# A change to a kernel

A Trainium2 kernel in raw Bass. Each change is traced through the code before it is run; then its result is given, and at the end why.

## The inputs

From the reference program:

~~~python
D_MODEL = 1024
BATCH = 1
SEQ = 256
DEPTH = 2
HEAD_DIM = 64
N_HEADS_GDN = 6
N_HEADS_DSW = 6
N_HEADS_SB = 4
D_GDN = N_HEADS_GDN * HEAD_DIM
D_DSW = N_HEADS_DSW * HEAD_DIM
D_SB = N_HEADS_SB * HEAD_DIM
D_MIX = D_GDN + D_DSW + D_SB
CONV_WIDTH = 4
GDN_CHUNK = 64
DSW_CONFIGS = ((128, 1), (512, 4), (2048, 16))
SB_BLOCK = 128
D_FF = 2816
N_EXPERTS = 8
TOP_K = 2
MOE_D_FF = 3584
PLE_DIM = 256
N_DENSE = (DEPTH + 1) // 2
N_MOE = DEPTH // 2
RMS_EPS = 1e-6
IN_SPLITS = (D_GDN,) * 4 + (N_HEADS_GDN,) * 2 + (D_DSW,) * 3 + (D_SB,) * 3
D_IN = 4 * D_GDN + 2 * N_HEADS_GDN + 3 * D_DSW + 3 * D_SB
kernel_name = 'hybrid_gdn_dilated_stickbreaking_moe'
F32 = jnp.float32
_drawn_inputs = setup_inputs
def setup_inputs(seed: int = 0) -> dict:
    key = jax.random.key(seed)
    ks = jax.random.split(key, 24)
    def nrm(k, shape, scale):
        return scale * jax.random.normal(k, shape, F32)
    dt = jnp.exp(jax.random.uniform(ks[6], (DEPTH, N_HEADS_GDN), F32, math.log(1e-3), math.log(1e-1)))
    return {
        'x': nrm(ks[0], (BATCH, SEQ, D_MODEL), 1.0),
        'p': nrm(ks[1], (DEPTH, BATCH, SEQ, PLE_DIM), 1.0),
        'attn_norm_w': 1.0 + nrm(ks[2], (DEPTH, D_MODEL), 0.02),
        'w_in': nrm(ks[3], (DEPTH, D_MODEL, D_IN), D_MODEL ** -0.5),
        'conv_w': nrm(ks[4], (DEPTH, CONV_WIDTH, 3 * D_GDN), CONV_WIDTH ** -0.5),
        'a_log': jnp.log(jax.random.uniform(ks[5], (DEPTH, N_HEADS_GDN), F32, 1.0, 16.0)),
        'dt_bias': dt + jnp.log(-jnp.expm1(-dt)),
        'gdn_norm_w': 1.0 + nrm(ks[7], (DEPTH, HEAD_DIM), 0.02),
        'dsw_norm_w': 1.0 + nrm(ks[8], (DEPTH, HEAD_DIM), 0.02),
        'sb_norm_w': 1.0 + nrm(ks[9], (DEPTH, HEAD_DIM), 0.02),
        'w_out': nrm(ks[10], (DEPTH, D_MIX, D_MODEL), D_MIX ** -0.5),
        'ffn_norm_w': 1.0 + nrm(ks[11], (DEPTH, D_MODEL), 0.02),
        'ffn_w1': nrm(ks[12], (N_DENSE, D_MODEL, D_FF), D_MODEL ** -0.5),
        'ffn_w3': nrm(ks[13], (N_DENSE, D_MODEL, D_FF), D_MODEL ** -0.5),
        'ffn_w2': nrm(ks[14], (N_DENSE, D_FF, D_MODEL), D_FF ** -0.5),
        'router_w': nrm(ks[15], (N_MOE, D_MODEL, N_EXPERTS), D_MODEL ** -0.5),
        'moe_w1': nrm(ks[16], (N_MOE, N_EXPERTS, D_MODEL, MOE_D_FF), D_MODEL ** -0.5),
        'moe_w3': nrm(ks[17], (N_MOE, N_EXPERTS, D_MODEL, MOE_D_FF), D_MODEL ** -0.5),
        'moe_w2': nrm(ks[18], (N_MOE, N_EXPERTS, MOE_D_FF, D_MODEL), MOE_D_FF ** -0.5),
        'ple_proj': nrm(ks[19], (DEPTH, PLE_DIM, D_MODEL), PLE_DIM ** -0.5),
        'ple_norm_w': 1.0 + nrm(ks[20], (DEPTH, D_MODEL), 0.02),
        'ple_gate': nrm(ks[21], (DEPTH, D_MODEL, D_MODEL), D_MODEL ** -0.5),
        'final_norm_w': 1.0 + nrm(ks[22], (D_MODEL,), 0.02),
    }
def setup_inputs(seed=0):
    import zlib
    import numpy as np
    out = dict(_drawn_inputs(seed))
    spreads = {}
    factors = {'gdn_norm_w': 18.714,
     'dsw_norm_w': 8.245,
     'sb_norm_w': 9.881,
     'ple_norm_w': 200.0,
     'final_norm_w': 22.621,
     'ffn_norm_w': 4.719}
    for name, (base, spread) in spreads.items():
        noise = np.random.default_rng([zlib.crc32(name.encode()), seed]).standard_normal(out[name].shape)
        drawn = base * np.exp(spread * noise) if base else spread * noise
        out[name] = jnp.asarray(drawn.astype(out[name].dtype))
    for name, factor in factors.items():
        out[name] = (out[name] * factor).astype(out[name].dtype)
    return out
~~~

## The kernel

This version passes the check below. Parts that the changes do not touch are left out, as marked.

~~~python
from contextlib import ExitStack
import numpy as np
import concourse.bass as bass
from concourse import mybir
ALU = mybir.AluOpType
ACT = mybir.ActivationFunctionType
F32 = mybir.dt.float32
F32R = mybir.dt.float32r
I32 = mybir.dt.int32
AX_X = mybir.AxisListType.X
P = 128
T, D = 256, 1024
NB = T // P
KC = D // P
# ... lines 15 to 63 left out
        before = self.last.get(bank)
# ... lines 65 to 78 left out
    for c, bank in banks:
        t.add(("T", occ, c), bank, "av")
EARLY, LATE = (0, 1), (2, 3)
# ... lines 82 to 88 left out
def mixer_tiles(t, L):
# ... lines 90 to 93 left out
    turn_tiles(t, 3 * L, [(c, (4, 5, 6, 7)[c]) for c in EARLY + LATE] if L == 0 else [(c, c) for c in LATE])
# ... lines 95 to 145 left out
    for m in range(2):
        for b in range(NB):
            t.add(("WO", L, b, m), 4 + 2 * m + b, "v")
        for c in (EARLY, LATE)[m]:
            t.add(("T", 3 * L + 1, c), c, "av")
def ple_tiles(t, L):
    for m in range(2):
        for b in range(NB):
            t.add(("PP", L, b, m), 2 * m + b, "")
        turn_tiles(t, 3 * L + 2, [(c, 4 + c) for c in (EARLY, LATE)[m]])
# ... lines 156 to 184 left out
        for m, b, bank in ((0, 0, 2), (0, 1, 6), (1, 0, 7), (1, 1, 3)):
# ... lines 186 to 212 left out
            tile["before"], tile["back"] = t.last[tile["bank"]], 1
# ... lines 214 to 228 left out
    for L in range(DEPTH):
# ... lines 230 to 264 left out
    before, signals = len(order), early[0]
# ... lines 266 to 273 left out
    after = order[before:]
    turns = order[:before]
    return dict(before=[key for key in turns if key[0] != "SCRATCH"], turns=turns, each=each, after=after, last=last,
                until=until, turn=turn,
                per_signal=per_signal)
# ... lines 279 to 332 left out
def build(nc, x, stream, experts, columns, rows, final_w, consts, out):
# ... lines 334 to 336 left out
    in_round, after = plan["turns"] + plan["each"], plan["turns"] + plan["after"]
# ... lines 338 to 342 left out
    with ExitStack() as ctx:
        def sb(name, shape, dt=F32):
            return ctx.enter_context(nc.sbuf_tensor(name, shape, dt))
        def sem(name):
            return ctx.enter_context(nc.semaphore(name))
        ps = ctx.enter_context(nc.psum_tensor("ps", [P, 8, 512], F32))
# ... lines 349 to 358 left out
        hn = sb("hn", [P, NB, D])
# ... lines 360 to 380 left out
        sizes = dict(xc=CQ * (T + 3) + 1, qkv=CQ * T, att=CA * T, z=NB * DG, dva=NB * HW * (HD + 1), sva=NB * DS,
                     dec=1536, mt=1536, xt=1536, xi=1536, ab=24, em=30, lnp=12, beta=12, g=12, gc=18, xa=12,
# ... lines 383 to 398 left out
        rrow = hn[:, 0, 0:T]
# ... lines 400 to 410 left out
        dec, mt, xt, xi = area("dec"), area("mt"), area("xt"), area("xi")
# ... lines 412 to 417 left out
        o = hn
# ... lines 419 to 434 left out
        osq = (attn[:, KC * T + 768:KC * T + 1536], area("dec", 0, NB * DG), attn[:, KC * T + 1536:KC * T + 2048])
# ... lines 436 to 480 left out
        xg = hn[:, 0, :]
        nil = part(place["mt"][0], D)
        row_gate = part(R0 + 200 + 256, NB * TOPK)
        f0 = place["dec"][0]
# ... lines 485 to 488 left out
        s_cst, s_blank = sem("constants_landed"), sem("zero_square_ready")
        s_fw = sem("final_weight_landed")
        s_land = [sem(f"weights_landed_{i}") for i in range(RING)]
        s_fill = sem("psum_filled")
# ... lines 493 to 531 left out
        def bank(key, start=0, width=512):
            return ps[:, tiles.at[key]["bank"], start:start + width]
# ... lines 534 to 668 left out
        def _(pool):
# ... lines 670 to 710 left out
            def mixers(L):
# ... lines 712 to 727 left out
                for g in range(GS):
                    pool.wait_ge(s_dexp, GS * L + g + 1)
                    d = dec[:, GW * g:GW * g + GW].rearrange("p (s i) -> p s i", s=3)
# ... lines 731 to 799 left out
            pool.dma_start(x_rows.rearrange("(b p) c -> p b c", p=P), hn[:, :, :]).then_inc(s_xrow, 16)
# ... lines 801 to 823 left out
        def _(act):
            st = Count(s_astep)
            split = Split(split_upper)
            def squares_of(occ, m, items=None):
                for b in range(NB):
                    residual_ready(act, occ, b, m, items)
                    nc.scalar.activation(hn[:, b, 512 * m:512 * m + 512], h[:, b, 512 * m:512 * m + 512], ACT.Square,
                                         accum_out=area("rs", 64 + 2 * m + b, 1)).then_inc(s_sumsq, 1)
            def turned_residual(occ, which, items=None):
                if occ == 0:
                    act.wait_ge(s_cols, 16)
                for c in which:
                    key = ("T", occ, c)
                    filled(act, key, items)
                    for k in (2 * c, 2 * c + 1):
                        ins = nc.scalar.activation(xh[:, T * k:T * k + T], bank(key, T * (k % 2), T), ACT.Copy,
                                                   scale=col(COL_NORM(occ) + k))
                    ins.then_inc(s_free["a"], 1)
# ... lines 842 to 858 left out
            def mixers(L):
                if L == 0:
                    turned_residual(0, EARLY)
                    split.behind(("T", 0, 3), most=1)
                    turned_residual(0, LATE)
# ... lines 864 to 866 left out
                else:
                    squares_of(3, 1)
                    turned_residual(3, LATE)
# ... lines 870 to 896 left out
                for g in range(GS):
                    drained(act, ("R", L, g), "v")
                    d = dec[:, GW * g:GW * g + GW]
# ... lines 900 to 1002 left out
                turned_residual(3 * L + 1, EARLY)
                squares_of(3 * L + 1, 1)
                turned_residual(3 * L + 1, LATE)
                if L == 0:
                    split.behind(("WO", L, 1, 1))
            def ple(L, items=None):
                occ = 3 * L + 2
                squares_of(occ, 0, items)
                turned_residual(occ, EARLY, items)
                squares_of(occ, 1, items)
                turned_residual(occ, LATE, items)
                split.behind(("PP", L, 1, 1), items)
                act.wait_ge(s_rstd, occ + 1)
                for m in range(2):
# ... lines 1017 to 1023 left out
                    if m == 0:
                        split.behind(key, items)
                        squares_of(occ + 1, 0)
                        if L == 0:
                            turned_residual(3, EARLY)
# ... lines 1029 to 1043 left out
            for b in range(NB):
                nc.scalar.activation(hn[:, b, :], h[:, b, :], ACT.Copy, scale=area("rstd", b, 1)).then_inc(s_hn, 1)
# ... lines 1046 to 1116 left out
        def _(dve):
# ... lines 1118 to 1125 left out
            def turned_residual(occ, which, items=None):
                for c in which:
                    key = ("T", occ, c)
                    drained(dve, key, "a", items)
                    for k in (2 * c, 2 * c + 1):
                        ins = nc.vector.scalar_tensor_tensor(out=xl[:, T * k:T * k + T], in0=bank(key, T * (k % 2), T),
                                                             scalar=col(COL_NORM(occ) + k),
                                                             in1=xh[:, T * k:T * k + T].bitcast(F32), op0=ALU.mult,
                                                             op1=ALU.subtract)
                    ins.then_inc(s_free["v"], 1)
# ... lines 1136 to 1167 left out
            def decays(L):
# ... lines 1169 to 1176 left out
                for g in range(GS):
                    filled(dve, ("R", L, g))
                    for k, b, at in group_heads(g):
                        ins = nc.vector.tensor_scalar(dec[:, system_at(k, b)],
# ... lines 1181 to 1213 left out
            def keys_with_keys(L):
# ... lines 1215 to 1217 left out
                for g in range(GS):
                    filled(dve, ("KK", L, g))
                    dve.wait_ge(s_dec, GS * L + g + 1)
                    for k, b, at in group_heads(g):
                        ins = nc.vector.scalar_tensor_tensor(out=mt[:, system_at(k, b)], in0=bank(("KK", L, g), at, P),
                                                             scalar=area("beta", b * HG + k, 1),
                                                             in1=dec[:, system_at(k, b)], op0=ALU.mult, op1=ALU.mult)
                    ins.then_inc(s_free["v"], 1)
            def queries_with_keys(L):
                for g in range(GS):
                    filled(dve, ("QK", L, g))
                    drained(dve, ("KK", L, g), "v")
                    d = dec[:, GW * g:GW * g + GW]
# ... lines 1231 to 1288 left out
                        nc.vector.tensor_tensor(es(L, k), es(L, k), cc("earlier"), ALU.mult).then_inc(s_sps, 1)
# ... lines 1290 to 1297 left out
                    nc.vector.scalar_tensor_tensor(out=zs(k), in0=zs(k), scalar=1.0, in1=cc("earlier"),
                                                   op0=ALU.min, op1=ALU.mult).then_inc(s_aT, 1)
# ... lines 1300 to 1380 left out
                    vb = heads(v[:, b, :], count)
                    ins = nc.vector.tensor_tensor(vb, vb, per_head(area("rs", start + b * count, count), count), ALU.mult)
                    if n == 1:
                        if b:
                            ins.then_inc(s_o, 1)
                    else:
                        ins.then_inc(st.sem, st.up())
                if n != 1:
                    step()
                    v = v.rearrange("p b (h e) -> p b h e", h=count)
                    nc.vector.tensor_tensor(v, v, head_weight(L, 1 if n == 0 else 2), ALU.mult).then_inc(s_o, 1)
            def turned_output(L, c):
                first, count, _ = OUT_TILES[c]
                drained(dve, ("OT", L, c), "a")
                at = slice(T * first, T * first + T * count)
                nc.vector.tensor_tensor(xl[:, at], bank(("OT", L, c), 0, T * count), xh[:, at].bitcast(F32),
                                        ALU.subtract).then_inc(s_free["v"], 1)
            def add_to_residual(key, b, m, it=None):
                filled(dve, key, it)
                v = h[:, b, 512 * m:512 * m + 512]
                nc.vector.tensor_tensor(v, v, bank(key), ALU.add).then_inc(s_free["v"], 1)
            def mixers(L):
                if L:
                    residual_ready(dve, 3 * L, 1, 1, None)
                nc.vector.memset(xc[:, :, 0:3], 0.0).then_inc(st.sem, st.up())
                step()
                if L == 0:
                    turned_residual(0, EARLY)
                    split.behind(("T", 0, 3), most=1)
                turned_residual(3 * L, LATE)
                split.behind(("T", 3 * L, 3))
                gates(L)
                split.behind(("J", L, 1, 0))
                for t in range(3):
                    convolved(L, t)
                    split.behind(("I", L, t))
                decays(L)
                squares_of_qk(L)
                split.behind(("I", L, 3))
                split.behind(("I", L, 4))
                key_factors(L)
                split.behind(("I", L, 5))
                keys_with_keys(L)
                convolved(L, 3)
                split.behind(("I", L, 6))
                convolved(L, 4)
                queries_with_keys(L)
                split.behind(("I", L, 7))
                late_channels(L, 7)
                split.behind(("I", L, 8))
                decayed_keys(L)
                late_channels(L, 8)
                late_channels(L, 9)
                split.behind(("I", L, 9))
                biased_scores(L)
                split.ahead(2)
                delta(L)
                output_heads(L)
                for m in range(2):
                    for b in range(NB):
                        add_to_residual(("WO", L, b, m), b, m)
                    if m == 0:
                        split.behind(("WO", L, 1, m))
                    turned_residual(3 * L + 1, (EARLY, LATE)[m])
                if L == 0:
                    split.behind(("WO", L, 1, 1))
            def ple(L, items=None):
                turned_residual(3 * L + 2, EARLY, items)
                turned_residual(3 * L + 2, LATE, items)
                split.behind(("PP", L, 1, 1), items)
                for m in range(2):
                    for b in range(NB):
                        drained(dve, ("PG", L, b, m), "a", items)
                        if m:
                            dve.wait_ge(s_ple, 4 * L + b + 1)
                        nc.vector.tensor_tensor(sgp[b], sig[b], bank(("PP", L, b, m)), ALU.mult).then_inc(s_free["v"], 1)
                        drained(dve, ("PP", L, b, m), "v", items)
                        v = h[:, b, 512 * m:512 * m + 512]
                        nc.vector.tensor_tensor(v, v, sgp[b], ALU.add).then_inc(s_ple, 1)
                    if m == 0:
                        split.behind(("PG", L, 1, m), items)
                        if L == 0:
                            turned_residual(3, EARLY)
            nc.vector.memset(hn[:, 0, 0:P], 0.0).then_inc(s_blank, 1)
            dve.wait_ge(s_cols, 16)
            nc.vector.memset(dva[:, :, :, HD], 1.0).then_inc(st.sem, st.up())
            mixers(0)
            row_of_rstd(("RB", DEPTH))
            for f in range(NF):
                filled(dve, ("H", f))
                nc.vector.tensor_tensor(ffs[f % 2], bank(("H", f), 0, T), rrow, ALU.mult).then_inc(s_ffa, 1)
                dve.wait_ge(s_ffs, f + 1)
                if f >= 2:
                    dve.wait_ge(s_ffg, f - 1)
                nc.vector.tensor_tensor(ffp[f % 2], ffs[f % 2], bank(("H", f), T, T), ALU.mult).then_inc(s_free["v"], 1)
                drained(dve, ("H", f), "v")
                nc.vector.tensor_copy(gh[:, f % 2, :], ffp[f % 2]).then_inc(st.sem, st.up())
                step()
                nc.vector.tensor_tensor(gl[:, f % 2, :], ffp[f % 2], gh[:, f % 2, :].bitcast(F32),
                                        ALU.subtract).then_inc(s_ffg, 1)
                split.behind(("H", f))
            for m in range(2):
                for b in range(NB):
                    filled(dve, ("Y2", b, m))
                    v = h[:, b, 512 * m:512 * m + 512]
                    nc.vector.scalar_tensor_tensor(out=v, in0=bank(("Y2", b, m)), scalar=area("rstd", b, 1), in1=v,
                                                   op0=ALU.mult, op1=ALU.add).then_inc(s_free["v"], 1)
            split.behind(("Y2", 1, 1))
            ple(0)
            dve.wait_ge(s_router, 1)
            nc.vector.tensor_tensor(rl, cols[:, COL_ROUTER:NCOL], rh.bitcast(F32), ALU.subtract).then_inc(s_router, 1)
            mixers(1)
            dve.wait_ge(s_rstd, 5)
            def gathered(when, it):
                for half in range(2):
                    drained(dve, ("GA", when, half), "a", it)
                    for q in range(4):
                        k = 4 * half + q
                        ins = nc.vector.scalar_tensor_tensor(out=xl[:, P * k:P * k + P], in0=bank(("GA", when, half), P * q, P),
                                                             scalar=col(COL_NORM(4) + k),
                                                             in1=xh[:, P * k:P * k + P].bitcast(F32), op0=ALU.mult,
                                                             op1=ALU.subtract)
                    ins.then_inc(s_free["v"], 1)
            def product(ph, j, it):
                drained(dve, ("A", ph, j), "a", it)
                filled(dve, ("B", ph, j), it)
                nc.vector.tensor_tensor(mg[j % 2], ms[j % 2], bank(("B", ph, j)), ALU.mult).then_inc(s_free["v"], 1)
            def first_selection():
                for b in range(NB):
                    ins = nc.vector.tensor_scalar(pick[:, b, :], cc("slots"), posi[:, b, 0:1], None, ALU.is_equal)
                ins.then_inc(s_pick, 1)
            def last_selection(i):
                for b in range(NB):
                    ins = nc.vector.tensor_scalar(pickg[:, b, :], cc("slots"), posi[:, b, bass.ds(i, 1)],
                                                  gati[:, b, bass.ds(i, 1)], ALU.is_equal, ALU.mult)
                ins.then_inc(s_pick, 1)
            def row_numbers():
                nc.vector.tensor_copy(token[:, :], cc("token")).then_inc(st.sem, st.up())
                nc.vector.tensor_scalar(ranked[:, 0], rank, 0.5, None, ALU.is_lt).then_inc(st.sem, st.up())
                nc.vector.tensor_scalar(past, pos1, P + 0.5, None, ALU.is_gt).then_inc(st.sem, st.up())
                nc.vector.scalar_tensor_tensor(out=moved, in0=oidx, scalar=float(NE), in1=cc("expert"), op0=ALU.add,
                                               op1=ALU.subtract).then_inc(st.sem, st.up())
                step()
                nc.vector.tensor_tensor(ranked[:, 1], sel, ranked[:, 0], ALU.subtract).then_inc(st.sem, st.up())
                nc.vector.tensor_tensor(item_of, past, moved.unsqueeze(1).broadcast_to([P, NB, NE]),
                                        ALU.mult).then_inc(st.sem, st.up())
                nc.vector.scalar_tensor_tensor(out=past, in0=past, scalar=-float(P), in1=pos1, op0=ALU.mult,
                                               op1=ALU.add).then_inc(st.sem, st.up())
                step()
                nc.vector.tensor_tensor(item_of, item_of, cc("expert").unsqueeze(1).broadcast_to([P, NB, NE]),
                                        ALU.add).then_inc(st.sem, st.up())
                step()
                for k in range(TOPK):
                    nc.vector.tensor_tensor(chosen[:, 0, k], ranked[:, k], item_of, ALU.mult).then_inc(st.sem, st.up())
                    nc.vector.tensor_tensor(chosen[:, 1, k], ranked[:, k], past, ALU.mult).then_inc(st.sem, st.up())
                    nc.vector.tensor_tensor(chosen[:, 2, k], ranked[:, k], gate, ALU.mult).then_inc(st.sem, st.up())
                step()
                for a in range(3):
                    nc.vector.tensor_reduce(of_rank[:, a], chosen[:, a], AX_X, ALU.add).then_inc(st.sem, st.up())
                nc.vector.tensor_scalar(y_limit, tabf[:, MORE + 3:MORE + 4], -0.5, None, ALU.add).then_inc(st.sem, st.up())
                step()
                item, place_in, g = (of_rank[:, a].rearrange("p k b -> p (k b)") for a in range(3))
                nc.vector.tensor_copy(row_gate, g).then_inc(st.sem, st.up())
                nc.vector.scalar_tensor_tensor(out=slot_row, in0=place_in, scalar=float(NI), in1=item, op0=ALU.mult,
                                               op1=ALU.add).then_inc(st.sem, st.up())
                nc.vector.scalar_tensor_tensor(out=y_row, in0=item, scalar=float(P), in1=place_in, op0=ALU.mult,
                                               op1=ALU.add).then_inc(st.sem, st.up())
# ... lines 1548 to 1673 left out
                    split.behind(("YY", ph, 1), it)
            split.behind(("A", "first", 0))
            split.behind(("B", "first", 0))
            dve.wait_ge(s_tab, 1)
            items = dve.value_load(table[0:1, MORE + 3:MORE + 4], min_val=NE - 1, max_val=NE - 1 + MORE)
            split.in_round()
            with dve.Fori(0, items) as i:
                rest_of_item("each", i)
            split.after()
            last_selection(items)
            rest_of_item("last", items)
            ple(1, items)
            dve.wait_ge(s_rstd, 7)
            dve.wait_ge(s_fw, 16)
            for b in range(NB):
                nc.vector.scalar_tensor_tensor(out=res[:, b, :], in0=h[:, b, :], scalar=area("rstd", b, 1), in1=finw,
                                               op0=ALU.mult, op1=ALU.mult).then_inc(s_res, 1)
        @block.tensor
        def _(pe):
            def opened(key, it=None):
                before = tiles.at[key]["before"]
                if before is None:
                    return
                back = tiles.at[key]["back"]
                for who, count in before["drained"].items():
                    pe.wait_ge(s_free[who], through(count - back * per_drain[who], it, per_drain[who]))
            def turned_residual(occ, which, items=None):
                residual_ready(pe, occ, NB - 1, which[0] // 2, items)
                for c in which:
                    opened(("T", occ, c), items)
                    for q in range(4):
                        k, b = 2 * c + q // 2, q % 2
                        ins = pe.transpose(bank(("T", occ, c), P * q, P), h[:, b, P * k:P * k + P], ident)
                    ins.then_inc(s_fill, 1)
            def row_of_rstd(key, occ):
                opened(key)
                pe.wait_ge(s_rstd, occ + 1)
                for b in range(NB):
                    ins = pe.matmul(bank(key, P * b, P), area("rstd", b, 1).broadcast_to([P, P]), ident, start=True, stop=True)
                ins.then_inc(s_fill, 1)
            def chunk_ready(turned, k, items=None):
                if turned is not None and k % 2 == 0:
                    drained(pe, turned + (k // 2,), "v", items)
            def product(out, a, b, start, stop):
                (ah, al), (bh, bl) = a, b
                pe.matmul(out, ah, bh, start=start, stop=False)
                pe.matmul(out, ah, bl, start=False, stop=False)
                return pe.matmul(out, al, bh, start=False, stop=stop)
            def upper_products(out, x, w, start):
                (xu, xd), (wu, _) = x, w
                pe.matmul(out, xu, wu, start=start, stop=False)
                return pe.matmul(out, xd, wu, start=False, stop=False)
            def lower_product(out, x, w, stop):
                return pe.matmul(out, x[0], w[1], start=False, stop=stop)
            def x_part(start, width):
                return xh[:, start:start + width], xl[:, start:start + width]
            def both_blocks(keys, name, width, items=None, turned=None, between=None):
                for half in range(2):
                    upper_ready(pe, name + (half,), items)
                    for b, key in enumerate(keys):
                        if half == 0:
                            opened(key, items)
                        for q in range(4):
                            k = 4 * half + q
                            if between is not None and (half, b, q) == between[0]:
                                between[1]()
                            if b == 0:
                                chunk_ready(turned, k, items)
                            upper_products(bank(key, 0, width), x_part(T * k + P * b, P),
                                           weights(name + (half,), width * q, width), k == 0)
                        if b == 0:
                            ready(pe, name + (half,), items)
                        for q in range(4):
                            k = 4 * half + q
                            ins = lower_product(bank(key, 0, width), x_part(T * k + P * b, P),
                                                weights(name + (half,), width * q, width), k == KC - 1)
                        if half:
                            ins.then_inc(s_fill, 1)
                    if half == 0:
                        ins.then_inc(s_used, 1)
# ... lines 1754 to 1760 stand in the diff
                    ready(pe, ("I", L, t))
                    opened(("I", L, t))
                    for c in (2 * t, 2 * t + 1):
                        if c < CQ + CA:
                            for k in range(KC):
                                ins = product(bank(("I", L, t), T * (c % 2), T),
                                              weights(("I", L, t), P * (KC * (c % 2) + k), P), x_part(T * k, T), k == 0,
                                              k == KC - 1)
                    ins.then_inc(s_fill, 1)
                for t in range(3):
                    channels(t)
                opened(("G", L))
                if L == 0:
                    pe.wait_ge(s_cst, 16)
                pe.wait_ge(s_g, L + 1)
                g12 = area("g")
                for b in range(NB):
                    pe.matmul(bank(("G", L), HG * b, HG), cc("upto"), g12[:, HG * b:HG * b + HG], start=True, stop=True)
                pe.matmul(bank(("G", L), 2 * HG, HG), ones, g12[:, 0:HG], start=True, stop=True).then_inc(s_fill, 1)
                for g in range(GS):
                    opened(("R", L, g))
                    for k, b, at in group_heads(g):
                        ins = pe.matmul(bank(("R", L, g), at, P), area("g", b * HG + k, 1).broadcast_to([P, P]),
                                        cc("upto"), start=True, stop=True)
                    ins.then_inc(s_fill, 1)
                channels(3)
                channels(4)
                channels(5)
                opened(("N2", L))
                pe.wait_ge(s_sq, L + 1)
                for b in range(NB):
                    for c in range(HG):
                        ins = pe.matmul(bank(("N2", L), 2 * HG * b + 2 * c, 2), squares[:, T * c + P * b:T * c + P * b + P],
                                        cc("headsum")[:, 0:P:HD], start=True, stop=True)
                ins.then_inc(s_fill, 1)
                channels(6)
                inner_products(L, "KK", 3)
                channels(7)
                inner_products(L, "QK", 0)
                channels(8)
                for c in range(3):
                    turned_qkv(L, c)
                channels(9)
                token_major(1, DW)
                window_products(L)
                stick_products(L)
                token_major(2, DS)
            def inner_products(L, kind, first):
                pe.wait_ge(s_silu, 3 * L + 2)
                for g in range(GS):
                    opened((kind, L, g))
                    for k, b, at in group_heads(g):
                        tok = slice(P * b, P * b + P)
                        ins = pe.matmul(bank((kind, L, g), at, P), qkv[lanes(k), 3 + k // 2, tok],
                                        qkv[lanes(k), first + k // 2, tok], start=True, stop=True)
                    ins.then_inc(s_fill, 1)
            def stick_products(L):
                for k in range(HS):
                    opened(("Z", L, k))
                    q, kk = att[lanes(k), 6 + k // 2, :], att[lanes(k), 8 + k // 2, :]
                    pe.matmul(bank(("Z", L, k), 0, T), kk[:, 0:P], q, start=True, stop=True)
                    pe.matmul(bank(("Z", L, k), T, P), kk[:, P:T], q[:, P:T], start=True, stop=True).then_inc(s_fill, 1)
            def window_products(L):
                pe.wait_ge(s_scaled, 7 * L + 7)
                pe.wait_ge(s_late, 3 * L + 3)
                for k in range(HW):
                    opened(("D", L, k))
                    q, kk = att[lanes(k), k // 2, :], att[lanes(k), 3 + k // 2, :]
                    pe.matmul(bank(("D", L, k), 0, P), q[:, 0:P], kk[:, 0:P], start=True, stop=True)
                    pe.matmul(bank(("D", L, k), P, T), q[:, P:T], kk, start=True, stop=True).then_inc(s_fill, 1)
            def turned_qkv(L, c):
                opened(("V", L, c))
                if c == 0:
                    pe.wait_ge(s_silu, 3 * L + 3)
                for k in range(3):
                    src = qkv[:, 6 + k, P * c:P * c + P] if c < 2 else qkv[:, 3 + k, 0:P]
                    ins = pe.transpose(bank(("V", L, c), P * k, P), src, ident)
                ins.then_inc(s_fill, 1)
            def lanes(k):
                return slice(HD * (k % 2), HD * (k % 2) + HD)
            def delta(L):
# ... lines 1842 to 1899 left out
                            key = ("WO", L, b, m)
                            if k == 0:
                                opened(key)
                            ins = product(bank(key), x_part(T * k + P * b, P), weights(("WO", L, m, k // 4), 512 * (k % 4), 512),
                                          k == 0, k == 5)
                            if k == 5:
                                ins.then_inc(s_fill, 1)
                        if k == 3:
                            ins.then_inc(s_used, 1)
                for lev in range(SMALL, NLEV):
                    for g in range(GS):
                        pe.wait_ge(s_cm, GS * ((NLEV - SMALL) * L + lev - SMALL) + g + 1)
                        if lev == SMALL:
                            pe.wait_ge(s_xin[0], 16 * L + 16)
                        else:
                            drained(pe, ("X", L, lev - 1, g), "v")
                        group("P", lev, g, cm, xi)
                        if lev > SMALL:
                            group("Y", lev - 1, g, xi, None)
                    for g in range(GS):
                        if lev == SMALL:
                            pe.wait_ge(s_xin[1], 16 * L + 16)
                        drained(pe, ("P", L, lev, g), "a")
                        if lev > SMALL:
                            drained(pe, ("Y", L, lev - 1, g), "a")
                        if lev < NLEV - 1:
                            update("X", lev, g, xt, pbuf, 0)
                        else:
                            update("Y", lev, g, pbuf, xt, 1)
                        for kind, k in aside(lev, g):
                            beside(kind, k)
                def heads_of(key, wait, lhs, rhs, out=None, which=range(HG)):
                    opened(key)
                    wait()
                    for n, k in enumerate(which):
                        dst = bank(key, HD * n, HD) if out is None else out(k)
                        ins = pe.matmul(dst, lhs(k), rhs(k), start=True, stop=True)
                    ins.then_inc(s_fill, 1)
                def system(ap, b):
                    return lambda k: ap[:, system_at(k, b)]
                def state(k):
                    return s1[lanes(k), HD * (k // 2):HD * (k // 2) + HD]
                drained_y = lambda: [drained(pe, ("Y", L, NLEV - 1, g), "v") for g in range(GS)]
                turned_output(0)
                turned_output(1)
                heads_of(("W0", L), lambda: (drained_y(), pe.wait_ge(s_vt, NB * L + 1)), system(xt, 0),
                         lambda k: vt[:, 0, HD * k:HD * k + HD])
                output_products(0, 0)
                heads_of(("S", L), lambda: drained(pe, ("W0", L), "v"), lambda k: kd[:, HD * k:HD * k + HD],
                         lambda k: vn[:, 0, HD * k:HD * k + HD],
                         lambda k: ps[lanes(k), tiles.at[("S", L)]["bank"], HD * (k // 2):HD * (k // 2) + HD])
                output_products(0, 1)
                def with_state(name, first):
                    for parity in range(2):
                        heads_of((f"{name}{parity}", L), lambda: drained(pe, ("S", L), "a"),
                                 lambda k: qkv[lanes(k), first + k // 2, P:T], state, which=range(parity, HG, 2))
                with_state("KS", 3)
                opened(("U", L))
                for k in range(HS):
                    pe.wait_ge(s_aT, HS * L + k + 1)
                    v = sva[:, :, HD * k:HD * k + HD]
                    pe.matmul(bank(("U", L), HD * k, HD), zs(k)[:, 0:P], v[:, 0, :], start=True, stop=True)
                    pe.matmul(bank(("U", L), DS + HD * k, HD), zs(k)[:, P:T], v[:, 0, :], start=True, stop=False)
                    ins = pe.matmul(bank(("U", L), DS + HD * k, HD), zs(k)[:, T:384], v[:, 1, :], start=False, stop=True)
                ins.then_inc(s_fill, 1)
                with_state("QS", 0)
                heads_of(("W1", L), lambda: pe.wait_ge(s_rr, L + 1), system(xt, 1), lambda k: rr[:, HD * k:HD * k + HD])
                heads_of(("O0", L), lambda: None, system(dec, 0), lambda k: vn[:, 0, HD * k:HD * k + HD])
                output_products(0, 2)
                heads_of(("O1", L), lambda: drained(pe, ("W1", L), "v"), system(dec, 1),
                         lambda k: vn[:, 1, HD * k:HD * k + HD])
                turned_output(4)
                output_products(1, 0, 1, 2)
                output_products(0, 6, 7)
                turned_output(2)
                turned_output(3)
                output_products(1, 6, 7)
                output_products(0, 3, 4, 5)
                output_products(1, 3)
                turned_residual(3 * L + 1, EARLY)
                output_products(1, 4, 5)
            def zero_products(count):
                for _ in range(count):
                    pe.matmul(ps[:, 7, 0:P], hn[:, 0, 0:P], hn[:, 0, 0:P], start=True, stop=True)
# ... lines 1984 to 1990 stand in the diff
                ready(pe, ("PP", L), items)
                for m in range(2):
                    for b in range(NB):
                        key = ("PP", L, b, m)
                        opened(key, items)
                        for k in range(PLE // P):
                            ins = product(bank(key), weights(("PT", L), T * k + P * b, P),
                                          weights(("PP", L), D * k + 512 * m, 512), k == 0, k == 1)
                        ins.then_inc(s_fill, 1)
                    turned_residual(3 * L + 2, (EARLY, LATE)[m], items)
                for m in range(2):
                    both_blocks([("PG", L, b, m) for b in range(NB)], ("PG", L, m), 512, items,
                                None if m else ("T", 3 * L + 2),
                                ((1, 0, 0), lambda: turned_residual(3, EARLY)) if m and L == 0 else None)
            pe.wait_ge(s_blank, 1)
            zero_products(12)
            pe.wait_ge(s_ident, 16)
            mixers(0)
            def dense_down(f):
                pe.wait_ge(s_ffg, f + 1)
                ready(pe, ("w2", f // 2))
                for m in range(2):
                    for b in range(NB):
                        if f == 0:
                            opened(("Y2", b, m))
                        ins = product(bank(("Y2", b, m)), (gh[:, f % 2, P * b:P * b + P], gl[:, f % 2, P * b:P * b + P]),
                                      weights(("w2", f // 2), D * (f % 2) + 512 * m, 512), f == 0, f == NF - 1)
                        if f == NF - 1:
                            ins.then_inc(s_fill, 1)
                if f % 2 and f < NF - 1:
                    ins.then_inc(s_used, 1)
            def dense_up(f, side, ks):
                for k in ks:
                    ins = product(bank(("H", f), T * side, T), weights(("w13", f), P * (KC * side + k), P),
                                  x_part(T * k, T), k == 0 and (side == 0 or f >= 2),
                                  k == KC - 1 and (side == 1 or f >= 2))
                return ins
            early, late = range(KC // 2), range(KC // 2, KC)
            for f in range(2):
                opened(("H", f))
                ready(pe, ("w13", f))
                for c in EARLY:
                    drained(pe, ("T", 1, c), "v")
                dense_up(f, 0, early)
                if f == 0:
                    turned_residual(1, LATE)
                dense_up(f, 1, early)
            for c in LATE:
                drained(pe, ("T", 1, c), "v")
            for f in range(NF):
                if f >= 2:
                    opened(("H", f))
                    ready(pe, ("w13", f))
                    dense_up(f, 0, early)
                dense_up(f, 0, late)
                dense_up(f, 1, range(KC) if f >= 2 else late).then_inc(s_fill, 1)
                if f == 0:
                    row_of_rstd(("RB", DEPTH), 1)
                else:
                    dense_down(f - 1)
            dense_down(NF - 1)
            ple(0)
            mixers(1)
            opened(("LG",))
            pe.wait_ge(s_router, 2)
            for k in range(KC):
                if k == KC // 2:
                    turned_residual(4, LATE)
                chunk_ready(("T", 4), k)
                at = slice(NE * k, NE * k + NE)
                ins = product(bank(("LG",), 0, T)[0:NE], (rh[:, at], rl[:, at]), x_part(T * k, T), k == 0, k == KC - 1)
            ins.then_inc(s_fill, 1)
            opened(("LT",))
            drained(pe, ("LG",), "a")
            for b in range(NB):
                ins = pe.transpose(bank(("LT",), NE * b, NE), logits[:, P * b:P * b + P], ident[0:NE, 0:NE])
            ins.then_inc(s_fill, 1)
            opened(("POS",))
            pe.wait_ge(s_sel, 1)
            pe.matmul(bank(("POS",), 0, NE), cc("upto"), sel[:, 0, :], start=True, stop=True)
# ... lines 2071 to 2075 left out
            def first_gather():
                pe.wait_ge(s_pick, 1)
                pe.wait_ge(s_hn, NB)
                for half in range(2):
                    key = ("GA", "first", half)
                    opened(key)
                    for q in range(4):
                        k = 4 * half + q
                        for b in range(NB):
                            ins = pe.matmul(bank(key, P * q, P), hn[:, b, P * k:P * k + P], pick[:, b, :], start=(b == 0),
# ... lines 2086 to 2262 left out
~~~

## The check

Each version is built for the chip and then run in the instruction-level simulator with its race detector on. The run must end, and the outputs must be finite and agree with the reference within bounds. A version can fail by a data race, a semaphore race, a deadlock, NaN or inf, wrong values, a read of memory that it has not written, or a refusal by the build. The simulator fills memory that was never written with NaN and refuses most reads of bytes that still belong to an earlier tile. The race detector takes semaphore waits and drains, with what follows from them, as order. Queue order serves between TensorE's matmuls and transposes, except in the row-tile case below; on another engine it does not order a compute instruction's write after an earlier compute instruction's read, whatever the distance. It also counts as data races, when nothing orders them, two engines on one PSUM bank and 32-partition quadrant, reads included; two matmuls from different row tiles of one tiling mode into one bank and quadrant; and two Pool instructions in which different Q7 cores both read or both write the same 16 partitions, the cores being counted from each operand's start partition. A wait on an engine's compute instruction covers its earlier compute instructions. Most reads of SBUF or PSUM bytes last written under another tensor's name are refused, padding included.

## Change 1, to the kernel above

~~~diff
--- before.py
+++ after.py
@@ -1754,7 +1754,7 @@
             def projections(L):
                 def token_major(g, width, turned=None, between=None):
                     both_blocks([("J", L, b, g) for b in range(NB)], ("J", L, g), width, None, turned, between)
-                late = ((0, 1, 2), lambda: turned_residual(3 * L, LATE))
+                late = ((0, 1, 2), lambda: turned_residual(3 * L, LATE)) if L else None
                 token_major(0, DG + 2 * HG, ("T", 3 * L), late)
                 row_of_rstd(("RB", L), 3 * L)
                 def channels(t):
@@ -1984,7 +1984,9 @@
             def mixers(L):
                 if L == 0:
                     turned_residual(0, EARLY)
-                    zero_products(8)
+                    zero_products(6)
+                    turned_residual(0, LATE)
+                    zero_products(5)
                 projections(L)
                 delta(L)
             def ple(L, items=None):
~~~

### Trace

1. Hunk by hunk.
 - Hunk 1 makes `late` `None` when `L` is 0, so `both_blocks` no longer calls `turned_residual(3 * L, LATE)` at `(0, 1, 2)`. For `L` = 1 nothing changes. It touches tiles `("T", 0, 2)` and `("T", 0, 3)`, `s_fill`, and the J accumulation.
 - Hunk 2 turns `zero_products(8)` into `zero_products(6)`, then `turned_residual(0, LATE)`, then `zero_products(5)`. It touches PSUM bank 7 columns 0 to 127, `hn[:, 0, 0:P]`, the banks of the LATE tiles, and `s_fill`.

2. Does `None` break `both_blocks`? The guard is `if between is not None and (half, b, q) == between[0]`, so `None` is skipped. `between` is passed through `token_major` unchanged. This closes.

3. Are the LATE transposes still issued exactly once for `L` = 0, and in the same `s_fill` order? `turned_residual` increments `s_fill` once per `c`. Before: T0, T1 in EARLY, then T2, T3 inside half 0 of the J products, then J at `if half: ins.then_inc(s_fill, 1)`. After: T0, T1, T2, T3, then J. `zero_products` increments nothing. The sequence of fill counts is the same, so the values that `filled` seeks keep their meaning.

4. Can moving the wait earlier deadlock? `turned_residual(0, LATE)` calls `residual_ready(pe, 0, 1, 1, None)`, whose body is left out. For occurrence 0 it concerns the input block. ACT and DVE handle EARLY first and then wait for LATE, while PE no longer has J products in front of LATE. In J, `chunk_ready` waits at `k` = 4 and 6 for `("T", 0, 2)` and `("T", 0, 3)`, which are now filled earlier. No cycle shows in the printed lines.

5. Which banks do the tiles hold? For `L` = 0, `turn_tiles(t, 3 * L, [(c, (4, 5, 6, 7)[c]) for c in EARLY + LATE] ...)` gives c = 0, 1, 2, 3 the banks 4, 5, 6, 7, through `t.add(("T", occ, c), bank, "av")`. So `("T", 0, 3)` is bank 7. The transposes for c = 3 write it at `P * q`: q = 0 writes columns 0 to 127 (k = 6, b = 0), q = 1 columns 128 to 255, up to q = 3 at columns 384 to 511. The fourth carries the `s_fill` increment.

6. What does `zero_products` write? `pe.matmul(ps[:, 7, 0:P], hn[:, 0, 0:P], hn[:, 0, 0:P], start=True, stop=True)`: bank 7, all partitions, columns 0 to 127, with no wait and no increment. The first 12 and the next 6 precede the T3 transposes in the PE queue, and PSUM writes from TensorE land in issue order, so those are harmless. The last 5 follow the T3 transposes. Each writes zeros (if `hn` still holds them) over the first quarter of `("T", 0, 3)`.

7. Does anything hold those 5 until the readers are done? ACT reads in `turned_residual(0, LATE)`: `filled(act, key, items)`, then `ACT.Copy` from `bank(key, T * (k % 2), T)`; for k = 6 that is bank 7 columns 0 to 255. DVE then reads the same bytes in `scalar_tensor_tensor` after `drained(dve, key, "a", items)`. ACT is released by the T3 increment, which the transpose posts before the 5 matmuls. PE waits on neither `s_free["a"]` nor `s_free["v"]` between `turned_residual(0, LATE)` and `zero_products(5)`. So matmul writes and ACT reads on the same bank and all four quadrants have no order. The Trainium skill's PSUM page states that a TensorE write and another engine's access of one bank and quadrant must be kept apart by a semaphore, whatever the columns. The race follows from the missing wait.

8. Is there a second effect on `hn`? In the old order the zero matmuls preceded the T2 and T3 fills, so waits on those covered their reads of `hn`. The last 5 now come after. `squares_of` writes `hn[:, b, 512 * m:...]` on ACT, but where it runs for occurrence 0 falls in lines left out, so this stays unproven and is not needed.

9. Would values also go wrong? If the 5 matmuls land before ACT's copy, k = 6, block 0 becomes zeros and the normed input loses 128 channels for 128 tokens. If they land between ACT's copy and DVE's read, `xl` gets minus `xh` there. That is finite damage, dependent on timing, while the lack of order exists on every schedule.

10. Weighing: the bank 7 overlap comes first and is present whatever the timing; wrong values rank second and the `hn` overlap third. The forecast is a data race between the trailing zero matmuls and the ACT and DVE reads of `("T", 0, 3)` in bank 7.

Verdict before the run: it fails with a data race (chance of passing: 3 in 100).

### Result

The version failed with a data race.

~~~text
PsumBankConflict: PSUM bank conflict (core 0): Activation READ(ps) and the earlier PE WRITE(ps) both use PSUM bank 7, partitions 0-31, and nothing orders them: the earlier instruction is PE instruction #39 and engine Activation is only synchronized with PE instructions through #34.
Prior Instruction I-5066 :  PE Matmult out=[dt.float32@ps_set+3584:[[4096, 128], [1, 128]]] in=[dt.float32@hn_set:[[2048, 128], [1, 128]], dt.float32@hn_set:[[2048, 128], [1, 128]]] start_tensor_calc=True stop_tensor_calc=True tile_size=(128, 128) tile_position=(0, 0) 
Current Instruction I-1955 : ACT Activation wait:S[psum_filled]>=4 out=[dt.float32r@xh_set+1536:[[2048, 128], [1, 256]]] in=[dt.float32@ps_set+3584:[[4096, 128], [1, 256]], 0, dt.float32@cols_set+6:[[184, 128], [1, 1]], 0] func=ActivationFunctionType.Copy 
~~~

## Trying a fix

Steps 5 to 7 found this. The PE write at `ps_set+3584` is a trailing `zero_products(5)` matmul in bank 7. The Activation that waits for `psum_filled` >= 4 is the copy of `("T", 0, 3)`, ordered only through PE #34, while the write is #39.

~~~diff
--- before.py
+++ after.py
@@ -1987,5 +1987,6 @@
                     zero_products(6)
                     turned_residual(0, LATE)
-                    zero_products(5)
+                    for _ in range(5):
+                        pe.matmul(ps[:, 0, 0:P], ident, ident, start=True, stop=True)
                 projections(L)
                 delta(L)
~~~

Tiles of occurrence 0 hold banks 4 to 7, so bank 0 is likely unused until PE itself opens its first tile there, later in the queue and with `start=True`. Reading `ident`, landed before `mixers(0)`, also removes the late read of `hn` from step 8, which ACT squares likely overwrite. No count changes. The remaining risks are a left-out early user of bank 0 and the earlier wait for the LATE residual half. Both look small. Chance of passing: 88 in 100.

The patched version passed the check.

The run confirms that the five moved matmuls no longer meet a reader in bank 7; the patched version was not run on a chip. The patch cures the fault without a new wait and gives up only the zeros: `ident` times `ident` writes an identity block into bank 0. That bank 0 is free there, and that ACT squares overwrite `hn`, were guesses at left-out lines. The pass bears out the first; no run tested the second alone.

## Why change 1 failed

The rule that decides the case is in the Trainium skill's PSUM page: TensorE writing a bank and quadrant that another engine reads needs a semaphore between them. The five matmuls stand behind the increment that releases the reader, so its wait does not cover them. Before the change all eight products of `mixers` stood ahead of the LATE transposes, and ACT's wait covered them.

On a chip. It would be harmed as well whenever the two overlap: that page reports a collision error and wrong data, and zeros could also replace turned values before they are read.

The trace in hindsight. Step 7 decided it, and step 5's bank assignment holds. The instruction numbers agree with the code: 12 zero products, 8 EARLY transposes, 6 zero products and 8 LATE transposes end at #34, and the five trailing matmuls end at #39. Step 4 rested partly on the unseen body of `residual_ready`; the patched version, which keeps the same moved transposes, shows no deadlock in the simulator. Step 8 left the `hn` overlap open, since the place of `squares_of` for occurrence 0 is left out. The result does not settle whether it was a fault, but the patched version lacks it, because the five trailing matmuls read `ident`. Step 9's zeroed block is likewise gone there; its effect on values was not run.

To carry over. When filler matmuls move behind a real PSUM write, compare their hard-coded bank with the banks of tiles already signalled: the readers' fill wait covers only PE work issued up to that increment.
